# A change to a kernel

A Trainium2 kernel in Tile. Each change is traced through the code before it is run; then its result is given, and at the end why.

## The inputs

From the reference program:

~~~python
D_MODEL = 1024
BATCH = 1
SEQ = 2048
DEPTH = 1
DEC_BATCH = 8
DEC_SEQ = 4
PAST_LEN = 16384
PAGE_SIZE = 128
D_ATT = D_MODEL // 2
N_HEADS_ATT = 8
HEAD_DIM_ATT = D_ATT // N_HEADS_ATT
D_MLSTM = D_MODEL - D_ATT
N_HEADS_MLSTM = 4
HEAD_DIM_MLSTM = D_MLSTM // N_HEADS_MLSTM
D_MIX = D_ATT + D_MLSTM
ROT_DIM = HEAD_DIM_ATT // 4
ROPE_THETA = 500000.0
DILATED_PATTERNS = ((128, 1), (512, 4), (2048, 16))
MAX_WINDOW = 2048
ATT_BLOCK = 128
CONV_WIDTH = 4
MLSTM_CHUNK = 128
EPS = 1e-6
NEG_INF = -1e30
SPLIT_SIZES = (D_ATT, D_ATT, D_ATT, D_ATT,
               D_MLSTM, D_MLSTM, D_MLSTM, D_MLSTM, D_MLSTM, N_HEADS_MLSTM, N_HEADS_MLSTM)
N_IN = sum(SPLIT_SIZES)
kernel_name = 'hymba_dilated_attn_mlstm_decode_step'
_drawn_inputs = setup_inputs
def setup_inputs(seed: int = 0) -> dict:
    key = jax.random.key(seed)
    ks = jax.random.split(key, 20)
    win_buf = min(MAX_WINDOW, PAST_LEN)
    nrm = lambda k, shp: jax.random.normal(k, shp, dtype=jnp.float32)
    return {
        'x_prompt': nrm(ks[0], (BATCH, SEQ, D_MODEL)),
        'x_sample': nrm(ks[1], (DEC_BATCH, DEC_SEQ, D_MODEL)),
        'cache_win_k': nrm(ks[2], (DEPTH, DEC_BATCH, win_buf, N_HEADS_ATT, HEAD_DIM_ATT)),
        'cache_win_v': nrm(ks[3], (DEPTH, DEC_BATCH, win_buf, N_HEADS_ATT, HEAD_DIM_ATT)),
        'state_conv': nrm(ks[4], (DEPTH, DEC_BATCH, CONV_WIDTH - 1, 2 * D_MLSTM)),
        'state_C': 0.1 * nrm(ks[5], (DEPTH, DEC_BATCH, N_HEADS_MLSTM, HEAD_DIM_MLSTM, HEAD_DIM_MLSTM)),
        'state_n': 0.1 * nrm(ks[6], (DEPTH, DEC_BATCH, N_HEADS_MLSTM, HEAD_DIM_MLSTM)),
        'state_m': 0.5 * nrm(ks[7], (DEPTH, DEC_BATCH, N_HEADS_MLSTM)),
        'norm_g': 1.0 + 0.02 * nrm(ks[8], (DEPTH, D_MODEL)),
        'w_in': nrm(ks[9], (DEPTH, D_MODEL, N_IN)) * D_MODEL ** -0.5,
        'conv_w': nrm(ks[10], (DEPTH, CONV_WIDTH, 2 * D_MLSTM)) * CONV_WIDTH ** -0.5,
        'conv_b': 0.02 * nrm(ks[11], (DEPTH, 2 * D_MLSTM)),
        'b_i': 0.1 * nrm(ks[12], (DEPTH, N_HEADS_MLSTM)),
        'b_f': jnp.linspace(3.0, 6.0, N_HEADS_MLSTM, dtype=jnp.float32)[None] + 0.1 * nrm(ks[13], (DEPTH, N_HEADS_MLSTM)),
        'mlstm_norm_g': 1.0 + 0.02 * nrm(ks[14], (DEPTH, D_MLSTM)),
        'w_out': nrm(ks[15], (DEPTH, D_MIX, D_MODEL)) * D_MIX ** -0.5,
        'final_norm_g': 1.0 + 0.02 * nrm(ks[16], (D_MODEL,)),
    }
def setup_inputs(seed=0):
    import zlib
    import numpy as np
    out = dict(_drawn_inputs(seed))
    spreads = {}
    factors = {}
    for name, (base, spread) in spreads.items():
        noise = np.random.default_rng([zlib.crc32(name.encode()), seed]).standard_normal(out[name].shape)
        drawn = base * np.exp(spread * noise) if base else spread * noise
        out[name] = __import__('jax').numpy.asarray(drawn.astype(out[name].dtype))
    for name, factor in factors.items():
        out[name] = (out[name] * factor).astype(out[name].dtype)
    return out
~~~

## The kernel

This version passes the check below. Parts that the changes do not touch are left out, as marked.

~~~python
import math
from contextlib import ExitStack
import numpy as np
import concourse.bass as bass
import concourse.bass_isa as bass_isa
import concourse.tile as tile
from concourse import mybir
F32 = mybir.dt.float32
I32 = mybir.dt.int32
F16 = mybir.dt.float16
BF16 = mybir.dt.bfloat16
AF = mybir.ActivationFunctionType
# ... lines 13 to 16 left out
P = 128
S = 2048
NT = S // P
D = 1024
KT = D // P
HA = 8
DA = 64
HB = 4
NB = 8
NTOK = 4
NS = NB * NTOK
WB = 2048
EPS = 1e-6
BIG = 3.0e38
XSC = 1024.0
USC = 2.0 ** -19
PBIAS = 14.0 * math.log(2.0)
KLN = -0.5 * math.log(128.0)
# ... lines 35 to 52 stand in the diff
        nc.vector.tensor_reduce(mx[:, j:j + 1], w, AX.XY, ALU.max, apply_absolute_value=True)
        wf.append(w)
    ar = G.small.tile([P, 1], F32, tag="war", name="war")
    am = G.small.tile([P, 1], F32, tag="wam", name="wam")
    nc.vector.tensor_tensor(am, mx[:, 0:1], mx[:, 1:2], ALU.max)
    nc.gpsimd.partition_all_reduce(ar, am, P, bass_isa.ReduceOp.max)
    nc.vector.tensor_scalar(ar, ar, 1e-15, 2.0 ** -14, ALU.max, ALU.mult)
    sc = G.small.tile([P, 1], F32, tag="wsc", name="wsc")
# ... lines 61 to 70 stand in the diff
        xl = x16[:, 1, kt, tok]
        nc.tensor.matmul(ps, lhsT=xh, rhs=hi[:, kt, cols], start=kt == 0, stop=False)
        nc.tensor.matmul(ps, lhsT=xh, rhs=lo[:, kt, cols], start=False, stop=False)
        nc.tensor.matmul(ps, lhsT=xl, rhs=hi[:, kt, cols], start=False, stop=kt == KT - 1)
def norm_columns(G, pool, pp, xf, x16, n, tag="", other=None):
    nc = G.nc
    sq = pool.tile([P, 4, n], F32, tag="sq" + tag, name="sq")
    if other is None:
# ... lines 79 to 82 left out
    nc.vector.tensor_tensor(sq[:, 0:2], sq[:, 0:2], sq[:, 2:4], ALU.add)
# ... lines 84 to 98 stand in the diff
def rope(nc, pool, u, rc, rs, n):
# ... lines 100 to 106 left out
def sample_matmuls(nc, ps, xd, hi, lo, cols):
    for kt in range(KT):
        x = xd[:, kt].rearrange("p a t -> p (a t)")
        nc.tensor.matmul(ps, lhsT=x, rhs=hi[:, kt, cols], start=kt == 0, stop=False)
        nc.tensor.matmul(ps, lhsT=x, rhs=lo[:, kt, cols], start=False, stop=kt == KT - 1)
def sample_sum(G, pool, out, ps, sc, n, tag="dhalf"):
    nc = G.nc
    t = pool.tile([P, 512], F32, tag=tag, name="dhalf")[:NS]
    nc.scalar.activation(t[:, :n], ps[NS:2 * NS, :n], AF.Copy, scale=sc[NS:2 * NS])
    a, b = ps[0:NS, :n], t[:, :n]
# ... lines 117 to 122 stand in the diff
        nc = G.nc
        t = lambda n, shape: pool.tile(shape, F32, tag=n, name=n)
        self.sc = t("d_sc", [P, 3, NB, NTOK, HA])
# ... lines 126 to 137 left out
    def project(self, j, hi, lo):
        G, nc, pool = self.G, self.G.nc, self.pool
        ps = self.pp.tile([P, 512], F32, tag="proj", name="ps_dp", bufs=4)
        sample_matmuls(nc, ps[:2 * NS], G.xd, hi, lo, slice(0, 512))
        inv = G.wainv[:, j:j + 1]
        if j < 3:
            dst = self.u[:, j]
# ... lines 145 to 155 left out
    def new_rows(self):
        G, nc, O = self.G, self.G.nc, self.O
        for j, n in ((1, "s_win_k"), (2, "s_win_v")):
            nc.gpsimd.dma_start(out=O[n][:, WB - NTOK:, :], in_=G.ds_scr[j].rearrange("(b t) e -> b t e", t=NTOK))
# ... lines 160 to 162 left out
        mask = self.c32[:, 0:4].unsqueeze(2).broadcast_to([NS, NTOK, HA])
        nc.vector.tensor_tensor(self.sn, self.sn, mask, ALU.add)
        mn = self.pool.tile([NS, HA], F32, tag="d_mn", name="d_mn")
        nc.vector.tensor_reduce(mn, self.sn.rearrange("p s h -> p h s"), AX.X, ALU.max)
# ... lines 167 to 180 stand in the diff
            nc.sync.dma_start(out=t[:, 0], in_=src)
        else:
            dil = (1, 4, 16)[a]
            src = src[WB - P * dil:].rearrange("(p r) e -> p r e", r=dil)
            nc.sync.dma_start(out=t, in_=src[:, 0:NTOK, :])
        return t
    def scores(self, b):
        G, nc = self.G, self.G.nc
        qb = self.pool.tile([P, NTOK, 512], F32, tag="d_qb", name="d_qb")
        nc.sync.dma_start(out=qb.rearrange("p t e -> p (t e)"),
                          in_=G.ds_scr[0].rearrange("(b t) e -> b (t e)", t=NTOK)[b].partition_broadcast(P))
# ... lines 192 to 200 left out
    def softmax(self):
        G, nc, pool = self.G, self.G.nc, self.pool
        sc = self.sc.rearrange("p a b t h -> p a (b t h)")
# ... lines 204 to 216 left out
        ps = self.pp.tile([P, 512], F32, tag="misc", name="ps_den")
# ... lines 218 to 256 left out
    def finish(self):
        G, nc = self.G, self.G.nc
        v = self.rep(2)
        vv = v.rearrange("p s (h d) -> p (s h) d", d=DA)
        nc.vector.tensor_tensor(vv, vv, self.sn.rearrange("p s h -> p (s h)").unsqueeze(2).broadcast_to([NS, NTOK * HA, DA]), ALU.mult)
# ... lines 262 to 265 left out
        nc.vector.tensor_tensor(vh, vh, self.rden.unsqueeze(2).broadcast_to([NS, HA, DA]), ALU.mult)
        nc.sync.dma_start(out=G.as_scr, in_=v[:, 0])
# ... lines 268 to 281 stand in the diff
        x16s = {}
        def xprep(g):
            xf = pool.tile([P, KT, 256], F32, tag="xf", name="xf")
            nc.sync.dma_start(out=xf, in_=I["xT"].rearrange("(kt p) t -> p kt t", p=P)[:, :, g * 256:(g + 1) * 256])
            x16 = pool.tile([P, 2, KT, 256], F16, tag="x16", name="x16", bufs=2)
            norm_columns(G, pool, pp, xf, x16, 256, other=x16[:, 1].rearrange("p k t -> p (k t)").bitcast(F32).rearrange("p (k t) -> p k t", k=4))
            nc.gpsimd.dma_start(out=G.x_scr[g], in_=x16.rearrange("p a k t -> p (a k t)"))
            x16s[g] = x16
        def tile_a(i):
            x16 = x16s[i // 2]
            tok = slice((i % 2) * P, (i % 2 + 1) * P)
            rows = slice(i * P, (i + 1) * P)
# ... lines 294 to 326 left out
            for j in range(2):
                nc.vector.tensor_scalar(z[:, j], ps[3 + j], G.wainv[:, 3 + j:4 + j], 0.5, ALU.mult, ALU.mult)
            nc.sync.dma_start(out=G.z_scr[rows, :], in_=z.rearrange("p a c -> p (a c)"))
            pg = pp.tile([P, 512], F32, tag="misc", name="ps_g")
            token_matmuls(nc, pg[:, :8], x16, tok, ghi, glo, slice(0, 8))
            nc.vector.tensor_scalar(G.gates[:, :, i], pg[:, :8], ginv, None, ALU.mult)
        xs = pool.tile([P, KT, NS], F32, tag="xs", name="xs")
        xprep(0)
        nc.sync.dma_start(out=xs, in_=I["xsT"].rearrange("(kt p) t -> p kt t", p=P))
        norm_columns(G, pool, pp, xs, G.xd.rearrange("p k a t -> p a k t"), NS, tag="s")
# ... lines 337 to 345 stand in the diff
        nc.vector.tensor_scalar(G.cqk, G.cqk, DA ** -0.5, None, ALU.mult)
        for i in range(NT):
# ... lines 348 to 350 left out
            if i == 1:
                for j in range(5):
                    SA.project(j, hi[j], lo[j])
                pg = pp.tile([P, 512], F32, tag="misc", name="ps_gs")
# ... lines 355 to 361 stand in the diff
                    SA.softmax()
            elif i >= 8:
                SA.values(i - 8)
        SA.finish()
def phase_gates(G, I, O):
    nc, tc = G.nc, G.tc
    with ExitStack() as st:
        pool = st.enter_context(tc.tile_pool(name="gt", bufs=1))
        pp = st.enter_context(tc.tile_pool(name="gp", bufs=1, space=PSUM))
# ... lines 371 to 379 left out
        nc.scalar.activation(ab, ab, AF.Exp, scale=-1.0)
        nc.scalar.activation(ab, ab, AF.Ln, bias=1.0)
        nc.vector.scalar_tensor_tensor(lf, f_t, 0.0, ab, ALU.min, ALU.subtract)
        R = 64
        ps = pt()
        nc.tensor.transpose(out=ps[:R, 0:P], in_=ic.rearrange("p h c -> p (h c)"), identity=G.idf)
        nc.tensor.transpose(out=ps[:R, P:2 * P], in_=lf.rearrange("p h c -> p (h c)"), identity=G.idf)
        io, lo, b, a, cm = (t(n, [R, P]) for n in ("gio", "glo2", "gb", "ga", "gcm"))
# ... lines 388 to 412 left out
        nc.scalar.activation(dec, mpc, AF.Exp, bias=nml)
        nc.vector.tensor_tensor(mi, b, M[:, 0], ALU.add)
        en, w = t("gen", [R, P]), t("gw", [R, P])
        nc.scalar.activation(en, mi, AF.Exp, scale=-1.0)
        nc.vector.tensor_scalar(a, a, KLN, None, ALU.add)
        nc.scalar.activation(w, a, AF.Exp, bias=nml)
# ... lines 419 to 421 left out
        for j, src in enumerate((a, w, en)):
# ... lines 423 to 425 left out
def sample_gates(G, I, O):
    nc, tc = G.nc, G.tc
    with ExitStack() as st:
# ... lines 429 to 438 left out
        nc.scalar.activation(ab, ab, AF.Exp, scale=-1.0)
        nc.scalar.activation(ab, ab, AF.Ln, bias=1.0)
        nc.vector.scalar_tensor_tensor(il[:, 4:8], f, 0.0, ab, ALU.min, ALU.subtract)
        ps = pp.tile([P, 512], F32, tag="gs", name="ps_gs1")
# ... lines 443 to 458 left out
        rows = t("rows", [HB, 2, NS])
# ... lines 460 to 468 left out
        nc.scalar.activation(en, m, AF.Exp, scale=-1.0)
# ... lines 470 to 473 left out
        for j, src in enumerate((a, w, en)):
# ... lines 475 to 477 left out
def phase_b(G, I, O):
    nc, tc = G.nc, G.tc
    with ExitStack() as st:
        pool = st.enter_context(tc.tile_pool(name="b", bufs=2))
        G.mask = pool.tile([P, 2 * P], F32, tag="mask", name="mask", bufs=1)
# ... lines 483 to 487 left out
        def loads(pr):
            L = Ctx()
            L.q = pool.tile([P, NT, 2, 2 * DA], F16, tag="qn", name="qn", bufs=1)
            L.k = pool.tile([P, NT, 2, 3 * DA], F16, tag="kn", name="kn", bufs=1)
            for dst, src in ((L.q, G.q_scr), (L.k, G.k_scr)):
                nc.sync.dma_start(out=dst.rearrange("p i h e -> p i (h e)"), in_=src[pr].rearrange("(i p) e -> p i e", p=P))
            L.v = [pool.tile([P, 16, 2, 130], F16, tag=f"v{j}", name=f"v{j}", bufs=1) for j in range(3)]
            vs = G.v_scr[pr]
            nc.sync.dma_start(out=L.v[2].rearrange("p s h e -> p (s h e)"), in_=vs.rearrange("(u r) e -> u (r e)", r=16))
            nc.sync.dma_start(out=L.v[1].rearrange("p (b r) h e -> p b (r h e)", b=4), in_=vs.rearrange("(b u r) e -> u b (r e)", b=4, r=4))
            nc.sync.dma_start(out=L.v[0].rearrange("p s h e -> p s (h e)"), in_=vs.rearrange("(i p) e -> p i e", p=P))
            L.o = [pool.tile([P, 16, 2, ROW], F32, tag=f"o{j}", name=f"o{j}", bufs=1) for j in range(3)]
            return L
        def stacks(L, h):
            dst = [pool.tile([P, S], F16, tag=f"st{j}", name=f"st{j}") for j in range(3)]
# ... lines 503 to 514 left out
        def units(st):
            out = []
            s16 = [x.rearrange("p (u r) -> p u r", r=16) for x in st]
            s4 = [x.rearrange("p (u r) -> p u r", r=4) for x in st]
            def unit(a, slot, v, r, b, chunks):
                keys = slice((b + 1 - len(chunks)) * P, (b + 1) * P)
                own = slice(b * P, (b + 1) * P)
                if r is None:
                    out.append((a, slot, v[0][:, own], [x[:, keys] for x in v[1:]], chunks))
                else:
                    out.append((a, slot, v[0][:, own, r], [x[:, keys, r] for x in v[1:]], chunks))
            for r in range(16):
                unit(2, r, s16, r, 0, (r,))
            for b in range(4):
                for r in range(4):
                    unit(1, b * 4 + r, s4, r, b, (r,) if b == 0 else ((b - 1) * 4 + r, b * 4 + r))
            for b in range(16):
                unit(0, b, st, None, b, (0,) if b == 0 else (b - 1, b))
            return out
        def batches(us):
            cur, width = [], 0
            for u in us:
                w = P * len(u[4])
                if width + w > 512:
                    yield cur
                    cur, width = [], 0
                cur.append(u)
                width += w
            yield cur
# ... lines 544 to 548 left out
        def flush(L, h, ob):
# ... lines 550 to 554 left out
            nc.scalar.activation(L.o[a][:, s0:s0 + n, h, 0:65], ob.ps[:, :n, :], AF.Copy)
            ob.reset()
# ... lines 557 to 563 stand in the diff
                    n = P * len(vc)
# ... lines 565 to 569 left out
                sc = pool.tile([P, 512], F32, tag="sc", name="sc", bufs=3)
                nm = pool.tile([P, 4], F32, tag="nm", name="nm", bufs=3)
                pr = pool.tile([P, 512], F32, tag="pr", name="pr", bufs=3)
                for j, (u, (x, n)) in enumerate(zip(batch, off)):
                    m = L.o[u[0]][:, u[1], h, 65:66]
# ... lines 575 to 580 stand in the diff
                th = pool.tile([P, 512], F16, tag="th", name="th", bufs=3)
                tl = pool.tile([P, 512], F16, tag="tl", name="tl", bufs=3)
                nc.scalar.activation(th[:, :w], tp[:, :w], AF.Copy)
                nc.vector.tensor_tensor(tl[:, :w], tp[:, :w], th[:, :w], ALU.subtract)
                c = 0
                for (a, s, q, k, vc) in batch:
                    if ob.items and (ob.items[0][0] != a or len(ob.items) == 7):
                        flush(L, h, ob)
                    if ob.ps is None:
# ... lines 590 to 600 left out
            flush(L, h, ob)
        for pr in range(4):
            L = loads(pr)
            for h in range(2):
                head(L, h)
            f = [x.rearrange("p s h e -> p s (h e)") for x in L.o]
            A = G.att_scr
# ... lines 608 to 618 stand in the diff
        nc.vector.scalar_tensor_tensor(t, t, -0.5, v, ALU.mult, ALU.mult)
        nc.vector.scalar_tensor_tensor(y, t, 1.5, y, ALU.add, ALU.mult)
# ... lines 621 to 638 stand in the diff
        nc.vector.tensor_scalar(cw, cw, 0.5, None, ALU.mult)
        gn = one.tile([P, 512], F32, tag="gn", name="gn")
        nc.sync.dma_start(out=gn, in_=I["mlstm_norm_g"].partition_broadcast(P))
        fg = one.tile([P, D], F32, tag="fg", name="fg")
        nc.sync.dma_start(out=fg, in_=I["final_norm_g"].partition_broadcast(P))
        tail = one.tile([P, 8, 3], F32, tag="tail", name="tail")
# ... lines 645 to 661 stand in the diff
                ps = proj()[:, :256]
                for kt in range(KT):
                    nc.tensor.matmul(ps, lhsT=hi[w][:, kt, cols], rhs=x16[:, 0, kt], start=kt == 0, stop=False)
                    nc.tensor.matmul(ps, lhsT=hi[w][:, kt, cols], rhs=x16[:, 1, kt], start=False, stop=False)
                    nc.tensor.matmul(ps, lhsT=lo[w][:, kt, cols], rhs=x16[:, 0, kt], start=False, stop=kt == KT - 1)
                pre = pool.tile([P, 259], F32, tag="pre", name="pre", bufs=2)
                nc.vector.tensor_copy(pre[:, 0:3], tail[:, ct])
                nc.scalar.activation(pre[:, 3:], ps, AF.Copy, scale=inv[:, w:w + 1])
                nc.vector.tensor_copy(tail[:, ct], pre[:, 256:259])
                d = pool.tile([P, 256], F32, tag="cd", name="cd", bufs=2)
                nc.vector.tensor_scalar(d, pre[:, 0:256], cw[:, ct, 0:1], cw[:, ct, 4:5], ALU.mult, ALU.add)
                for j in range(1, 4):
                    nc.vector.scalar_tensor_tensor(d, pre[:, j:j + 256], cw[:, ct, j:j + 1], d, ALU.mult, ALU.add)
# ... lines 675 to 684 stand in the diff
            token_matmuls(nc, ps, x16, tok, hi[2], lo[2], slice(0, 512))
            nc.scalar.activation(v[:, :, 0:128], ps.rearrange("p (h d) -> p h d", h=HB), AF.Copy, scale=inv[:, 2:3])
            og = pool.tile([P, HB, P], F32, tag="og", name="og", bufs=2)
# ... lines 688 to 701 stand in the diff
                pt = pp.tile([P, 1024], F16, tag="yt", name="ps_yt", bufs=1)
                for kt in range(KT):
                    nc.tensor.transpose(out=pt[:, kt * P:(kt + 1) * P], in_=src[:, kt * P:(kt + 1) * P], identity=G.idh)
                if j:
# ... lines 706 to 719 stand in the diff
            ym = G.small.tile([P, 2], F32, tag="ym", name="ym")[:n]
            nc.vector.tensor_reduce(ym[:, 0:1], y, AX.X, ALU.max, apply_absolute_value=True)
            nc.vector.tensor_scalar(ym[:, 0:1], ym[:, 0:1], 1e-15, 2.0 ** -14, ALU.max, ALU.mult)
            nc.vector.reciprocal(ym[:, 1:2], ym[:, 0:1])
            yh = pool.tile([P, D], F16, tag="yh", name="yh")[:n]
            yl = pool.tile([P, D], F16, tag="yl", name="yl")[:n]
            nc.scalar.activation(yh, y, AF.Copy, scale=ym[:, 1:2])
            nc.vector.scalar_tensor_tensor(yl, y, ym[:, 1:2], yh, ALU.mult, ALU.subtract)
            return ym, yh, yl
        def final_norm(x, junk, out, n):
            ss = G.small.tile([P, 1], F32, tag="fss", name="fss")[:n]
            nc.scalar.activation(junk.bitcast(BF16), x, AF.Square, accum_out=ss)
            rs = rsqrt(nc, G.small, ss, 1.0 / D, 1, n, tag="fr")
            nc.vector.scalar_tensor_tensor(x, x, rs, fg[:n], ALU.mult, ALU.mult)
            nc.sync.dma_start(out=out, in_=x)
# ... lines 735 to 741 stand in the diff
            nc.vector.scalar_tensor_tensor(t4, nq, -1.0, nq, ALU.mult, ALU.max)
# ... lines 743 to 749 left out
            r = rsqrt(nc, G.small, ss, 1.0 / P, HB, n, tag="mr")
# ... lines 751 to 763 stand in the diff
            ps = pp.tile([P, 512], F32, tag="st", name="ps_st")
            pk = pp.tile([P, 512], F32, tag="st", name="ps_kt")
            for h in range(HB):
                nc.scalar.activation(Mb[:, h], Mb[:, h], AF.Exp, scale=-1.0, bias=G.gcols[:, 0, h * NT + c:h * NT + c + 1])
                nc.tensor.matmul(ps[:, h * P:(h + 1) * P], lhsT=qk[4 + h][:, tok], rhs=qk[h][:, tok], start=True, stop=True)
            for h in range(HB):
                nc.tensor.transpose(out=pk[:, h * P:(h + 1) * P], in_=qk[4 + h][:, tok], identity=G.idf)
            W = pool.tile([P, 512], F32, tag="W", name="W")
            nc.vector.tensor_tensor(W, ps, Mb.rearrange("p h t -> p (h t)"), ALU.mult)
            kw = pool.tile([P, HB, P], F32, tag="kw", name="kw")
# ... lines 774 to 779 left out
            for a in range(2):
                pn = pp.tile([P, 2, 129], F32, tag="num", name="ps_num", bufs=3)
                for j in range(2):
                    h = 2 * a + j
                    nc.tensor.matmul(pn[:, j], lhsT=W[:, h * P:(h + 1) * P], rhs=v[:, h], start=True, stop=c == 0)
                    if c:
                        nc.tensor.matmul(pn[:, j], lhsT=qi[:, h], rhs=Co[:, h], start=False, stop=True)
                nc.vector.tensor_copy(nq[:, 2 * a:2 * a + 2], pn[:, :, 128])
                nc.vector.scalar_tensor_tensor(hs[:, 2 * a:2 * a + 2], og[:, 2 * a:2 * a + 2], 1.0, pn[:, :, 0:128], ALU.add, ALU.mult)
                pc = pp.tile([P, 2, 129], F32, tag="num", name="ps_C", bufs=3)
                for j in range(2):
                    h = 2 * a + j
                    nc.tensor.matmul(pc[:, j], lhsT=kw[:, h], rhs=v[:, h], start=True, stop=True)
                    if c:
                        nc.vector.scalar_tensor_tensor(Cn[:, h], Co[:, h], G.decay[:, h * NT + c:h * NT + c + 1], pc[:, j], ALU.mult, ALU.add)
                    else:
                        nc.vector.tensor_copy(Cn[:, h], pc[:, j])
# ... lines 797 to 806 stand in the diff
            nc.vector.tensor_tensor(M, A[:, 0, :, 65], A[:, 1, :, 65], ALU.max)
            nc.vector.tensor_tensor(M, M, A[:, 2, :, 65], ALU.max)
            nc.vector.tensor_tensor(w, A[:, :, :, 65], M.unsqueeze(1).broadcast_to([P, 3, HA]), ALU.subtract)
            nc.scalar.activation(w, w, AF.Exp)
            nc.vector.tensor_tensor(wd, w, A[:, :, :, 64], ALU.mult)
            nc.vector.tensor_tensor(M, wd[:, 0], wd[:, 1], ALU.add)
            nc.vector.tensor_tensor(M, M, wd[:, 2], ALU.add)
            nc.vector.reciprocal(M, M)
            nc.vector.tensor_scalar(M, M, G.isc[:, 2:3], None, ALU.mult)
            nc.vector.tensor_tensor(w, w, M.unsqueeze(1).broadcast_to([P, 3, HA]), ALU.mult)
            t = A[:, :, :, 0:DA]
            for a in range(3):
                eng = nc.vector if a == 0 else nc.gpsimd
                eng.tensor_tensor(t[:, a], t[:, a], w[:, a].unsqueeze(2).broadcast_to([P, HA, DA]), ALU.mult)
            nc.vector.tensor_tensor(t[:, 0], t[:, 0], t[:, 1], ALU.add)
# ... lines 822 to 829 stand in the diff
                return (T, U)[k][:rows, at[k] - n:at[k]]
            pre = cut(0, 8 * NB * 7).rearrange("p (c b j) -> p c b j", c=8, b=NB)
            d = cut(0, 8 * NS).rearrange("p (c r) -> p c r", c=8)
            th = cut(0, 8 * NS).rearrange("p (c r) -> p c r", c=8)
            qk = cut(0, 8 * NS).rearrange("p (c r) -> p c r", c=8)
            kz = cut(0, 512, NS)
            C = [cut(1, HB * 129).rearrange("p (h e) -> p h e", h=HB) for _ in range(2)]
            Dm = cut(1, HB * NS, NS).rearrange("p (h t) -> p h t", h=HB)
            W = cut(1, HB * NS, NS).rearrange("p (h t) -> p h t", h=HB)
            qi = cut(1, HB * NS).rearrange("p (h t) -> p h t", h=HB)
            sn = [cut(1, NB * HB).rearrange("p (b h) -> p b h", h=HB) for _ in range(2)]
# ... lines 841 to 851 left out
            ps = pp.tile([P, 8, 2 * NS], F32, tag="st", name="ps_dqk")
# ... lines 853 to 872 left out
            v = pool.tile([P, HB, 129], F32, tag="cv", name="dv", bufs=2)[:NS]
# ... lines 874 to 877 left out
            og = pool.tile([P, HB, P], F32, tag="og", name="dog", bufs=2)[:NS]
# ... lines 879 to 885 left out
            ps = pp.tile([P, 512], F32, tag="st", name="ps_ds")
            pk = pp.tile([P, 512], F32, tag="st", name="ps_dk")
# ... lines 888 to 893 left out
            kw = pool.tile([P, HB, P], F32, tag="kw", name="dkw")[:NS]
# ... lines 895 to 909 left out
                    pc = pp.tile([P, 2, 129], F32, tag="st", name="ps_dC")
# ... lines 911 to 918 left out
            gz = pool.tile([P, 2, 512], F32, tag="gz", name="dgz")[:NS]
# ... lines 920 to 924 left out
            for a in range(2):
                nc.vector.tensor_copy(nq[:, 2 * a:2 * a + 2], pn[a][:NS, :, 128])
                nc.vector.scalar_tensor_tensor(hs[:, 2 * a:2 * a + 2], og[:, 2 * a:2 * a + 2], 1.0, pn[a][:NS, :, 0:128], ALU.add, ALU.mult)
            head_norm(hs, nq, G.scols[:, 2], gz[:, 1], y, kw, NS)
            att = pool.tile([P, HB, P], F32, tag="kw", name="datt")[:NS].rearrange("p h d -> p (h d)")
            nc.sync.dma_start(out=att, in_=G.as_scr)
            nc.vector.tensor_tensor(y[:, 0:512], att, gz[:, 0], ALU.mult)
            return y
        def sample_out(y):
            ym, yh, yl = split_y(y, NS)
            yt = pool.tile([P, KT, 2, NS], F16, tag="yt", name="dyt")
            pt = pp.tile([P, KT, 2, NS], F16, tag="yt", name="ps_dyt", bufs=1)
            for j, src in enumerate((yh, yl)):
# ... lines 938 to 971 stand in the diff
        G.k_scr = dram.tile([4, S, 384], F16, tag="k_scr", name="k_scr")
        G.v_scr = dram.tile([4, S, 260], F16, tag="v_scr", name="v_scr")
# ... lines 974 to 979 stand in the diff
        G.dm_scr = dram.tile([2, NS, HA], F32, tag="dm_scr", name="dm_scr")
        G.sg_scr = dram.tile([2, HB, NS], F32, tag="sg_scr", name="sg_scr")
        G.sd_scr = dram.tile([HB, NB], F32, tag="sd_scr", name="sd_scr")
        G.g_scr = dram.tile([2, 64, P], F32, tag="g_scr", name="g_scr")
        G.d_scr = dram.tile([64, 1], F32, tag="d_scr", name="d_scr")
        def cst(name, shape, dt=F32):
            return const.tile(shape, dt, tag=name, name=name)
        def load(name, shape, src=None):
# ... lines 988 to 999 stand in the diff
        G.xd = cst("xd", [P, KT, 2, NS], F16)
        G.gates_s = cst("gates_s", [NS, 8])
        G.scols = cst("scols", [NS, 3, HB])
        G.sdec = cst("sdec", [P, HB * NB])
        G.gcols = cst("gcols", [P, 3, 64])
        G.decay = cst("decay", [P, 64])
        G.gbias = cst("gbias", [P, 8])
        for j, n in enumerate(("b_i", "b_f")):
            nc.sync.dma_start(out=G.gbias[:, 4 * j:4 * j + 4], in_=I[n].partition_broadcast(P))
        G.idf = load("c_id", [P, P])
        G.idh = cst("idh", [P, P], F16)
        nc.vector.tensor_copy(G.idh, G.idf)
        nc.scalar.preload_act_table_set("natural_log_exp_and_others")
# ... lines 1013 to 1026 stand in the diff
    "0x1.0000000000000p+0", "0x1.8d275e0000000p-3", "0x1.3411900000000p-5", "0x1.ddee9c0000000p-8",
    "0x1.72ba440000000p-10", "0x1.1f91f00000000p-12", "0x1.be21880000000p-15", "0x1.5a0f4e0000000p-17")]
def _rope_table(pos):
    inv = np.array(_INV_FREQ, np.float32)
    ang = pos.astype(np.float32)[:, None] * inv[None, :]
    c, s = np.cos(ang), np.sin(ang)
    return np.concatenate([c, c, -s, s], axis=1).astype(np.float32)
def constants():
    rp = _rope_table(np.arange(S)).reshape(NT, P, 32).transpose(1, 0, 2)
    t = np.arange(P)
    prev = np.where(t[:, None] <= t[None, :], 0.0, -BIG)
# ... lines 1038 to 1043 left out
    sidx, tok = np.arange(NTOK)[None, :], (r % NTOK)[:, None]
# ... lines 1045 to 1074 left out
OUTS = {
# ... lines 1076 to 1090 left out
def kernel(**inputs):
# ... lines 1092 to 1095 left out
    I = {n: nc.dram_tensor(n, a.shape, mybir.dt.from_np(a.dtype), kind="ExternalInput").ap() for n, a in arrays.items()}
    O = {n: nc.dram_tensor(n, s, F32, kind="ExternalOutput").ap() for n, s in OUTS.items()}
# ... lines 1098 to 1117 left out
~~~

## The check

Each version is built for the chip and then run in the instruction-level simulator with its race detector on. The run must end, and the outputs must be finite and agree with the reference within bounds. A version can fail by a data race, a semaphore race, a deadlock, NaN or inf, wrong values, a read of memory that it has not written, or a refusal by the build. The simulator fills memory that was never written with NaN and refuses most reads of bytes that still belong to an earlier tile. Tile gives a tile its slot at its first write; tiles of one tag take their slots in the order in which the code first writes them, while other ready work may be reordered; a deadlock over slots is found when the kernel is built.

## Change 1, to the kernel above

~~~diff
--- before.py
+++ after.py
@@ -35,18 +35,18 @@
 ROW = 66
 class Ctx:
     pass
-def weights(G, hi, lo, inv, src, n, g=None, rowscale=1.0 / XSC):
+def weights(G, pool, inv, src, n, g=None, rowscale=1.0 / XSC, sb=None, dst=None):
     nc = G.nc
     mx = G.small.tile([P, 2], F32, tag="wmx", name="wmx")
     half = KT // 2
     wf = []
     for j in range(2):
-        w = G.wpool.tile([P, half, n], F32, tag="wf", name="wf")
+        w = pool.tile([P, half, n], F32, tag="wf", name="wf", bufs=2)
         nc.sync.dma_start(out=w, in_=src[:, j * half:(j + 1) * half, :])
         if g is not None:
             for kt in range(half):
                 gk = g[:, j * half + kt:j * half + kt + 1]
-                if kt % 2:
+                if kt % 2 or sb is None:
                     nc.gpsimd.tensor_scalar(w[:, kt, :], w[:, kt, :], gk, 0.0, ALU.mult, ALU.add)
                 else:
                     nc.scalar.activation(w[:, kt, :], w[:, kt, :], AF.Copy, scale=gk)
@@ -61,10 +61,16 @@
     nc.vector.reciprocal(sc, ar)
     nc.vector.tensor_scalar(inv, ar, rowscale, None, ALU.mult)
     for j in range(2):
-        h, l = hi[:, j * half:(j + 1) * half, :], lo[:, j * half:(j + 1) * half, :]
-        nc.scalar.activation(h, wf[j], AF.Copy, scale=sc)
+        ks = slice(j * half, (j + 1) * half)
+        if sb is None:
+            t = pool.tile([P, 2, half, n], F16, tag="wst", name="wst")
+        else:
+            t = sb[:, :, ks]
+        nc.scalar.activation(t[:, 0], wf[j], AF.Copy, scale=sc)
         for kt in range(half):
-            nc.vector.scalar_tensor_tensor(l[:, kt], wf[j][:, kt], sc, h[:, kt], ALU.mult, ALU.subtract)
+            nc.vector.scalar_tensor_tensor(t[:, 1, kt], wf[j][:, kt], sc, t[:, 0, kt], ALU.mult, ALU.subtract)
+        if dst is not None:
+            nc.sync.dma_start(out=dst[:, :, ks], in_=t)
 def token_matmuls(nc, ps, x16, tok, hi, lo, cols):
     for kt in range(KT):
         xh = x16[:, 0, kt, tok]
@@ -84,15 +90,7 @@
     nc.vector.tensor_tensor(sq[:, 0], sq[:, 0], sq[:, 1], ALU.add)
     ps = pp.tile([P, 512], F32, tag="misc", name="ps_ss")
     nc.tensor.matmul(ps[:, :n], lhsT=G.ones, rhs=sq[:, 0], start=True, stop=True)
-    v = pool.tile([P, n], F32, tag="nv" + tag, name="nv")
-    y = pool.tile([P, n], F32, tag="ny" + tag, name="ny")
-    t = pool.tile([P, n], F32, tag="nt" + tag, name="nt")
-    nc.vector.tensor_scalar(v, ps[:, :n], 1.0 / D, EPS, ALU.mult, ALU.add)
-    nc.scalar.activation(t, v, AF.Ln)
-    nc.scalar.activation(y, t, AF.Exp, scale=-0.5, bias=G.lnx)
-    nc.vector.tensor_tensor(t, y, y, ALU.mult)
-    nc.vector.scalar_tensor_tensor(t, t, -0.5 / (XSC * XSC), v, ALU.mult, ALU.mult)
-    nc.vector.scalar_tensor_tensor(y, t, 1.5, y, ALU.add, ALU.mult)
+    y = rsqrt(nc, pool, ps[:, :n], 1.0 / (D * XSC * XSC), n, tag="n" + tag, eps=EPS / (XSC * XSC))
     nc.vector.tensor_tensor(xf, xf, y.unsqueeze(1).broadcast_to([P, KT, n]), ALU.mult)
     nc.scalar.activation(x16[:, 0], xf, AF.Copy)
     nc.vector.tensor_tensor(x16[:, 1], xf, x16[:, 0], ALU.subtract)
@@ -117,6 +115,11 @@
     if len(out.shape) == 3:
         a, b = (x.rearrange("p (h d) -> p h d", h=out.shape[1]) for x in (a, b))
     nc.vector.scalar_tensor_tensor(out, a, sc[0:NS], b, ALU.mult, ALU.add)
+def bulk(G, n, after):
+    with G.tc.issue_after(after.ins):
+        for _ in range(min(n, len(G.bulk))):
+            dst, src = G.bulk.pop(0)
+            G.nc.gpsimd.dma_start(out=dst, in_=src)
 class SampleAttention:
     def __init__(self, G, I, O, pool, pp):
         self.G, self.I, self.O, self.pool, self.pp = G, I, O, pool, pp
@@ -167,14 +170,14 @@
         nc.sync.dma_start(out=G.dm_scr[0], in_=mn)
     def rep(self, j):
         G, nc = self.G, self.G.nc
-        r = self.pool.tile([P, NTOK, 512], F32, tag="d_kv", name="d_rep", bufs=3)[:NS]
+        r = self.pool.tile([P, NTOK, 512], F32, tag="d_kv", name="d_rep", bufs=2)[:NS]
         src = G.ds_scr[j].rearrange("(b t) e -> b (t e)", t=NTOK)
         for b in range(NB):
             nc.sync.dma_start(out=r[b * NTOK:(b + 1) * NTOK].rearrange("p t e -> p (t e)"), in_=src[b].partition_broadcast(NTOK))
         return r
     def piece(self, name, b, a):
         nc = self.G.nc
-        t = self.pool.tile([P, NTOK, 512], F32, tag="d_kv", name="d_kv", bufs=3)
+        t = self.pool.tile([P, NTOK, 512], F32, tag="d_kv", name="d_kv", bufs=2)
         src = self.I[name][b]
         if a == 0:
             src = src[WB - P:]
@@ -268,14 +271,15 @@
 def phase_a(G, I, O):
     nc, tc = G.nc, G.tc
     wv = I["w_in"].rearrange("(kt p) c -> p kt c", p=P)
+    wo = I["w_out"].rearrange("(kt p) c -> p kt c", p=P)
     with ExitStack() as st:
         wa = st.enter_context(tc.tile_pool(name="wa", bufs=1))
         pool = st.enter_context(tc.tile_pool(name="a", bufs=1))
         pp = st.enter_context(tc.tile_pool(name="ap", bufs=2, space=PSUM))
-        hi = [wa.tile([P, KT, 512], F16, tag=f"hi{j}", name=f"wahi{j}") for j in range(5)]
-        lo = [wa.tile([P, KT, 512], F16, tag=f"lo{j}", name=f"walo{j}") for j in range(5)]
-        ghi = wa.tile([P, KT, 8], F16, tag="ghi", name="ghi")
-        glo = wa.tile([P, KT, 8], F16, tag="glo", name="glo")
+        wp = [wa.tile([P, 2, KT, 512], F16, tag=f"wa{j}", name=f"wa{j}") for j in range(5)]
+        hi, lo = [w[:, 0] for w in wp], [w[:, 1] for w in wp]
+        wg = wa.tile([P, 2, KT, 8], F16, tag="wg", name="wg")
+        ghi, glo = wg[:, 0], wg[:, 1]
         G.rope_p = wa.tile([P, NT, 32], F32, tag="rope_p", name="rope_p")
         nc.sync.dma_start(out=G.rope_p, in_=I["c_rope_p"])
         ginv = wa.tile([P, 1], F32, tag="ginv", name="ginv")
@@ -337,9 +341,9 @@
         SA = SampleAttention(G, I, O, pool, pp)
         for j in range(5):
             c0 = j * 512 if j < 4 else 4096
-            weights(G, hi[j], lo[j], G.wainv[:, j:j + 1], wv[:, :, c0:c0 + 512], 512, G.gcol)
+            weights(G, pool, G.wainv[:, j:j + 1], wv[:, :, c0:c0 + 512], 512, G.gcol, sb=wp[j])
             if j == 0:
-                weights(G, ghi, glo, ginv, wv[:, :, 4608:4616], 8, G.gcol)
+                weights(G, pool, ginv, wv[:, :, 4608:4616], 8, G.gcol, sb=wg)
                 xprep(1)
         nc.vector.tensor_scalar(G.isc, G.wainv, XSC * 512.0, None, ALU.mult)
         nc.vector.tensor_tensor(G.cqk, G.isc[:, 0:1], G.isc[:, 1:2], ALU.mult)
@@ -355,7 +359,13 @@
                 sample_matmuls(nc, pg[:2 * NS, :8], G.xd, ghi, glo, slice(0, 8))
                 sample_sum(G, pool, G.gates_s, pg, ginv, 8)
                 SA.new_rows()
-            elif 2 <= i <= 7:
+            if 3 <= i <= 8:
+                j = i - 3
+                if j < 4:
+                    weights(G, pool, G.cinv[:, j:j + 1], wv[:, :, 2048 + j * 512:2560 + j * 512], 512, G.gcol, dst=G.w_scr[j])
+                else:
+                    weights(G, pool, G.cinv[:, j:j + 1], wo[:, :, (j - 4) * 512:(j - 3) * 512], 512, None, rowscale=1.0, dst=G.w_scr[j])
+            if 2 <= i <= 7:
                 for b in ((2 * i - 4, 2 * i - 3) if i < 4 else (i,)):
                     SA.scores(b)
                 if i == 7:
@@ -557,7 +567,7 @@
         def head(L, h):
             st = stacks(L, h)
             ob = Obank()
-            for batch in batches(units(st)):
+            for nb, batch in enumerate(batches(units(st))):
                 sp = pps.tile([P, 512], F32, tag="s", name="ps_s")
                 off, w = [], 0
                 for (a, s, q, k, vc) in batch:
@@ -575,6 +585,9 @@
                     nc.vector.tensor_tensor_reduce(sc[:, x:x + n], sp[:, x:x + n], G.mask[:, 2 * P - n:], G.cqk, -BIG, ALU.add, ALU.max, m)
                     nc.vector.tensor_scalar(nm[:, j:j + 1], m, -1.0, PBIAS, ALU.mult, ALU.add)
                     nc.scalar.activation(pr[:, x:x + n], sc[:, x:x + n], AF.Exp, bias=nm[:, j:j + 1])
+                if nb in (3, 9, 15):
+                    beat = pool.tile([P, 1], F32, tag="beat", name="beat")
+                    bulk(G, 1, nc.gpsimd.tensor_copy(beat, nm[:, 0:1]))
                 tp = ppt.tile([P, 512], F32, tag="t", name="ps_t")
                 for c in range(w // P):
                     nc.tensor.transpose(out=tp[:, c * P:(c + 1) * P], in_=pr[:, c * P:(c + 1) * P], identity=G.idf)
@@ -608,11 +621,11 @@
             nc.sync.dma_start(out=A[2, pr].rearrange("(u s) e -> u s e", s=16), in_=f[2])
             nc.sync.dma_start(out=A[1, pr].rearrange("(b u r) e -> u b (r e)", b=4, r=4), in_=f[1].rearrange("p (b r) e -> p b (r e)", b=4))
             nc.sync.dma_start(out=A[0, pr].rearrange("(i p) e -> p i e", p=P), in_=f[0])
-def rsqrt(nc, pool, x, mul, n, rows=P, tag="rq"):
+def rsqrt(nc, pool, x, mul, n, rows=P, tag="rq", eps=EPS):
     v = pool.tile([P, n], F32, tag=tag + "v", name=tag + "v")[:rows]
     y = pool.tile([P, n], F32, tag=tag + "y", name=tag + "y")[:rows]
     t = pool.tile([P, n], F32, tag=tag + "t", name=tag + "t")[:rows]
-    nc.vector.tensor_scalar(v, x, mul, EPS, ALU.mult, ALU.add)
+    nc.vector.tensor_scalar(v, x, mul, eps, ALU.mult, ALU.add)
     nc.vector.tensor_scalar(y.bitcast(I32), v.bitcast(I32), -0.5, float(0x5F3759DF), ALU.mult, ALU.add)
     for _ in range(3):
         nc.vector.tensor_tensor(t, y, y, ALU.mult)
@@ -621,18 +634,14 @@
     return y
 def phase_c(G, I, O):
     nc, tc = G.nc, G.tc
-    wv = I["w_in"].rearrange("(kt p) c -> p kt c", p=P)
-    wo = I["w_out"].rearrange("(kt p) c -> p kt c", p=P)
     with ExitStack() as st:
-        wb = st.enter_context(tc.tile_pool(name="wb", bufs=1))
         pool = st.enter_context(tc.tile_pool(name="c", bufs=1))
         one = st.enter_context(tc.tile_pool(name="c1", bufs=1))
         pp = st.enter_context(tc.tile_pool(name="cp", bufs=2, space=PSUM))
-        hi = [wb.tile([P, KT, 512], F16, tag=f"bhi{j}", name=f"wbhi{j}") for j in range(4)]
-        lo = [wb.tile([P, KT, 512], F16, tag=f"blo{j}", name=f"wblo{j}") for j in range(4)]
-        ohi = [wb.tile([P, KT, 512], F16, tag=f"ohi{j}", name=f"wohi{j}") for j in range(2)]
-        olo = [wb.tile([P, KT, 512], F16, tag=f"olo{j}", name=f"wolo{j}") for j in range(2)]
-        inv = one.tile([P, 8], F32, tag="binv", name="binv")
+        wo = [one.tile([P, 2, KT, 512], F16, tag=f"wo{j}", name=f"wo{j}") for j in range(2)]
+        hi, lo = [w[:, 0] for w in G.wb], [w[:, 1] for w in G.wb]
+        ohi, olo = [w[:, 0] for w in wo], [w[:, 1] for w in wo]
+        inv = G.cinv
         hinv = one.tile([P, 4], F32, tag="bhinv", name="bhinv")
         cw = one.tile([P, 8, 5], F32, tag="cw", name="cw")
         nc.sync.dma_start(out=cw, in_=I["conv"])
@@ -645,17 +654,17 @@
         nc.vector.memset(tail, 0.0)
         big = one.tile([P, P], F32, tag="big", name="big")
         nc.sync.dma_start(out=big, in_=I["c_causal"])
-        for j in range(4):
-            weights(G, hi[j], lo[j], inv[:, j:j + 1], wv[:, :, 2048 + j * 512:2560 + j * 512], 512, G.gcol)
-            nc.vector.tensor_scalar(hinv[:, j:j + 1], inv[:, j:j + 1], 0.5, None, ALU.mult)
+        nc.vector.tensor_scalar(hinv, inv[:, 0:4], 0.5, None, ALU.mult)
         for j in range(2):
-            weights(G, ohi[j], olo[j], inv[:, 5 + j:6 + j], wo[:, :, j * 512:(j + 1) * 512], 512, None, rowscale=1.0)
+            nc.sync.dma_start(out=wo[j], in_=G.w_scr[4 + j])
         state = {}
         def proj():
             return pp.tile([P, 512], F32, tag="proj", name="ps_c")
-        def group(g):
+        def x_load(g):
             x16 = pool.tile([P, 2, KT, 256], F16, tag="cx", name="cx", bufs=2)
             nc.sync.dma_start(out=x16.rearrange("p a k t -> p (a k t)"), in_=G.x_scr[g])
+            return x16
+        def qk_project(x16):
             qk = [pool.tile([P, 256], F32, tag=f"qk{ct}", name=f"qk{ct}") for ct in range(8)]
             for ct in range(8):
                 w, cols = ct // 4, slice((ct % 4) * P, (ct % 4 + 1) * P)
@@ -675,10 +684,24 @@
                 th = pool.tile([P, 256], F32, tag="cth", name="cth", bufs=2)
                 nc.scalar.activation(th, d, AF.Tanh)
                 nc.vector.scalar_tensor_tensor(qk[ct], th, 1.0, d, ALU.add, ALU.mult)
-            for i in range(2):
-                token_tile(2 * g + i, x16, qk, slice(i * P, (i + 1) * P))
-        def token_tile(c, x16, qk, tok):
+            return qk
+        def loads(c):
             rows = slice(c * P, (c + 1) * P)
+            T = Ctx()
+            T.z = pool.tile([P, 2, 512], F32, tag="z", name="z")
+            nc.sync.dma_start(out=T.z.rearrange("p a c -> p (a c)"), in_=G.z_scr[rows, :])
+            gr = G.g_scr.rearrange("a (h c) t -> a c h t", h=HB)
+            T.Mb = pool.tile([P, HB, P], F32, tag="Mb", name="Mb")
+            nc.sync.dma_start(out=T.Mb, in_=gr[0, c].partition_broadcast(P))
+            if c:
+                T.qi = pool.tile([P, HB, P], F32, tag="qi", name="qi")
+                nc.sync.dma_start(out=T.qi, in_=gr[1, c].partition_broadcast(P))
+            T.A = pool.tile([P, 3, HA, ROW], F32, tag="wf", name="A", bufs=2)
+            nc.sync.dma_start(out=T.A.rearrange("p a (r h) e -> p (a r) (h e)", r=4), in_=G.att_scr.rearrange("a r t e -> t (a r) e")[rows])
+            T.x = pool.tile([P, D], F32, tag="xn", name="xn", bufs=2)
+            nc.sync.dma_start(out=T.x, in_=I["x"][rows, :])
+            return T
+        def vo_project(x16, tok):
             v = pool.tile([P, HB, 129], F32, tag="cv", name="cv", bufs=2)
             nc.vector.memset(v[:, :, 128:129], 1.0)
             ps = proj()
@@ -688,14 +711,16 @@
             ps = proj()
             token_matmuls(nc, ps, x16, tok, hi[3], lo[3], slice(0, 512))
             nc.scalar.activation(og.rearrange("p h d -> p (h d)"), ps, AF.Tanh, scale=hinv[:, 3:4])
-            z = pool.tile([P, 2, 512], F32, tag="z", name="z")
-            nc.sync.dma_start(out=z.rearrange("p a c -> p (a c)"), in_=G.z_scr[rows, :])
+            return v, og
+        def gated(c, T, qk, tok, v, og):
             gz = pool.tile([P, 2, 512], F32, tag="gz", name="gz")
-            gates(z, gz, gn)
-            sz, gz = gz[:, 0], gz[:, 1]
+            bulk(G, 3, gates(T.z, gz, gn))
             y = pool.tile([P, D], F32, tag="y", name="y")
-            mlstm(c, qk, tok, v, og, gz, y)
-            merge(c, sz, y)
+            merge(T.A, gz[:, 0], y)
+            mlstm(c, T, qk, tok, v, og, gz[:, 1], y)
+            return y
+        def project_out(c, T, y):
+            rows = slice(c * P, (c + 1) * P)
             ym, yh, yl = split_y(y, P)
             yt = pool.tile([P, 2, KT, P], F16, tag="yt", name="yt")
             for j, src in enumerate((yh, yl)):
@@ -706,14 +731,13 @@
                     nc.vector.tensor_copy(yt[:, j].rearrange("p k t -> p (k t)"), pt)
                 else:
                     nc.scalar.activation(yt[:, j].rearrange("p k t -> p (k t)"), pt, AF.Copy)
-            x = pool.tile([P, D], F32, tag="xn", name="xn")
-            nc.sync.dma_start(out=x, in_=I["x"][rows, :])
+            x = T.x
             for j in range(2):
                 ps = proj()
                 token_matmuls(nc, ps, yt, slice(0, P), ohi[j], olo[j], slice(0, 512))
                 cs = slice(j * 512, (j + 1) * 512)
                 yi = G.small.tile([P, 1], F32, tag="yi", name="yi")
-                nc.vector.tensor_tensor(yi, ym[:, 0:1], inv[:, 5 + j:6 + j], ALU.mult)
+                nc.vector.tensor_tensor(yi, ym[:, 0:1], inv[:, 4 + j:5 + j], ALU.mult)
                 nc.vector.scalar_tensor_tensor(x[:, cs], ps, yi, x[:, cs], ALU.mult, ALU.add)
             final_norm(x, yh, O["y_prompt"][rows, :], P)
         def split_y(y, n):
@@ -735,7 +759,7 @@
         def gates(z, gz, gn):
             nc.scalar.activation(gz, z, AF.Tanh)
             nc.vector.scalar_tensor_tensor(gz, gz, 1.0, z, ALU.add, ALU.mult)
-            nc.gpsimd.tensor_tensor(gz[:, 1], gz[:, 1], gn, ALU.mult)
+            return nc.gpsimd.tensor_tensor(gz[:, 1], gz[:, 1], gn, ALU.mult)
         def head_norm(hs, nq, en, gz, y, junk, n):
             t4 = G.small.tile([P, HB], F32, tag="t4", name="t4")[:n]
             ss = G.small.tile([P, HB], F32, tag="s4", name="s4")[:n]
@@ -751,13 +775,10 @@
             nc.vector.tensor_tensor(r, r, nq, ALU.mult)
             for h in range(HB):
                 nc.vector.scalar_tensor_tensor(y[:, 512 + h * P:512 + (h + 1) * P], hs[:, h], r[:, h:h + 1], gz[:, h * P:(h + 1) * P], ALU.mult, ALU.mult)
-        def mlstm(c, qk, tok, v, og, gz, y):
-            gr = G.g_scr.rearrange("a (h c) t -> a c h t", h=HB)
-            Mb = pool.tile([P, HB, P], F32, tag="Mb", name="Mb")
-            nc.sync.dma_start(out=Mb, in_=gr[0, c].partition_broadcast(P))
-            qi = pool.tile([P, HB, P], F32, tag="qi", name="qi")
+        def mlstm(c, T, qk, tok, v, og, gz, y):
+            Mb = T.Mb
             if c:
-                nc.sync.dma_start(out=qi, in_=gr[1, c].partition_broadcast(P))
+                qi = T.qi
                 for h in range(HB):
                     nc.gpsimd.tensor_tensor(qi[:, h], qi[:, h], qk[h][:, tok], ALU.mult)
             nc.gpsimd.tensor_tensor(Mb, Mb, big.unsqueeze(1).broadcast_to([P, HB, P]), ALU.add)
@@ -797,10 +818,7 @@
             state["C"] = Cn
             en = G.gcols[:, 2].rearrange("p (h c) -> p h c", h=HB)[:, :, c]
             head_norm(hs, nq, en, gz, y, W.rearrange("p (h t) -> p h t", h=HB), P)
-        def merge(c, sz, y):
-            rows = slice(c * P, (c + 1) * P)
-            A = pool.tile([P, 3, HA, ROW], F32, tag="A", name="A")
-            nc.sync.dma_start(out=A.rearrange("p a (r h) e -> p (a r) (h e)", r=4), in_=G.att_scr.rearrange("a r t e -> t (a r) e")[rows])
+        def merge(A, sz, y):
             M = G.small.tile([P, HA], F32, tag="aM", name="aM")
             w = G.small.tile([P, 3, HA], F32, tag="aw", name="aw")
             wd = G.small.tile([P, 3, HA], F32, tag="awd", name="awd")
@@ -822,8 +840,8 @@
             nc.vector.tensor_tensor(t[:, 0], t[:, 0], t[:, 2], ALU.add)
             nc.vector.tensor_tensor(y[:, 0:512].rearrange("p (h d) -> p h d", d=DA), t[:, 0], sz.rearrange("p (h d) -> p h d", d=DA), ALU.mult)
         def sample_mlstm():
-            T = G.wpool.tile([P, KT // 2, 512], F32, tag="wf", name="dT").rearrange("p a c -> p (a c)")
-            U = G.wpool.tile([P, KT // 2, 512], F32, tag="wf", name="dU").rearrange("p a c -> p (a c)")
+            T = pool.tile([P, KT // 2, 512], F32, tag="wf", name="dT", bufs=2).rearrange("p a c -> p (a c)")
+            U = pool.tile([P, KT // 2, 512], F32, tag="wf", name="dU", bufs=2).rearrange("p a c -> p (a c)")
             at = [0, 0]
             def cut(k, n, rows=P):
                 at[k] += n
@@ -938,34 +956,51 @@
                 for kt in range(KT):
                     nc.tensor.transpose(out=pt[:, kt, j], in_=src[:, kt * P:(kt + 1) * P], identity=G.idh[:NS, :NS])
             nc.vector.tensor_copy(yt, pt)
-            x = pool.tile([P, D], F32, tag="xn", name="dx")[:NS]
+            x = pool.tile([P, D], F32, tag="xn", name="dx", bufs=2)[:NS]
             nc.sync.dma_start(out=x, in_=I["xs"])
             for j in range(2):
                 ps = proj()
                 sample_matmuls(nc, ps[:2 * NS], yt, ohi[j], olo[j], slice(0, 512))
                 cs = slice(j * 512, (j + 1) * 512)
                 yi = G.small.tile([P, 1], F32, tag="yi", name="dyi")
-                nc.vector.tensor_tensor(yi[:NS], ym[:, 0:1], inv[:NS, 5 + j:6 + j], ALU.mult)
+                nc.vector.tensor_tensor(yi[:NS], ym[:, 0:1], inv[:NS, 4 + j:5 + j], ALU.mult)
                 t = pool.tile([P, 512], F32, tag="W", name="dh2")[:NS]
                 nc.scalar.activation(t, ps[NS:2 * NS], AF.Copy)
                 nc.vector.tensor_tensor(t, t, ps[:NS], ALU.add)
                 nc.vector.scalar_tensor_tensor(x[:, cs], t, yi[:NS], x[:, cs], ALU.mult, ALU.add)
             final_norm(x, yh, O["y_sample"], NS)
-        ys = sample_mlstm()
-        sample_out(ys)
-        for g in range(8):
-            group(g)
+        x16, nxt = x_load(0), None
+        prev = None
+        for c in range(NT):
+            tok = slice((c % 2) * P, (c % 2 + 1) * P)
+            if c % 2 == 0:
+                if c:
+                    x16 = nxt
+                qk = qk_project(x16)
+            v, og = vo_project(x16, tok)
+            if c % 2 == 0 and c + 2 < NT:
+                nxt = x_load(c // 2 + 1)
+            if c == 0:
+                ys = sample_mlstm()
+                sample_out(ys)
+                L = loads(0)
+            if prev is not None:
+                project_out(*prev)
+            y = gated(c, L, qk, tok, v, og)
+            prev = (c, L, y)
+            if c + 1 < NT:
+                L = loads(c + 1)
+        project_out(*prev)
         nc.sync.dma_start(out=O["p_convT"], in_=tail.rearrange("p a b -> p (a b)"))
         C = state["C"]
         nc.sync.dma_start(out=O["p_C"].rearrange("h d e -> d h e"), in_=C[:, :, 0:128])
         nc.sync.dma_start(out=O["p_nT"], in_=C[:, :, 128])
-def body(tc, I, O, stage=9, dbg=None):
+def body(tc, I, O, dbg=None):
     nc = tc.nc
     G = Ctx()
     G.nc, G.tc = nc, tc
     with ExitStack() as st:
         const = st.enter_context(tc.tile_pool(name="const", bufs=1))
-        G.wpool = st.enter_context(tc.tile_pool(name="wstage", bufs=2))
         G.small = st.enter_context(tc.tile_pool(name="small", bufs=2))
         dram = st.enter_context(tc.tile_pool(name="scr", bufs=1, space=DRAM))
         G.q_scr = dram.tile([4, S, 256], F16, tag="q_scr", name="q_scr")
@@ -974,6 +1009,7 @@
         G.z_scr = dram.tile([S, 1024], F32, tag="z_scr", name="z_scr")
         G.x_scr = dram.tile([8, P, 2 * KT * 256], F16, tag="x_scr", name="x_scr")
         G.att_scr = dram.tile([3, 4, S, 2 * ROW], F32, tag="att_scr", name="att_scr")
+        G.w_scr = dram.tile([6, P, 2, KT, 512], F16, tag="w_scr", name="w_scr")
         G.ds_scr = dram.tile([3, NS, 512], F32, tag="ds_scr", name="ds_scr")
         G.zs_scr = dram.tile([NS, 1024], F32, tag="zs_scr", name="zs_scr")
         G.as_scr = dram.tile([NS, 512], F32, tag="as_scr", name="as_scr")
@@ -988,12 +1024,14 @@
             t = cst(name, shape)
             nc.sync.dma_start(out=t, in_=I[name] if src is None else src)
             return t
+        rows = (WB - NTOK) // 4
+        G.bulk = [(O["s_win_" + n][b, j * rows:(j + 1) * rows], I["cache_win_" + n][b, NTOK + j * rows:NTOK + (j + 1) * rows])
+                  for b in range(NB) for n in ("k", "v") for j in range(4)]
         G.ones = cst("ones", [P, P])
         nc.vector.memset(G.ones, 1.0)
-        G.lnx = cst("lnx", [P, 1])
-        nc.vector.memset(G.lnx, math.log(XSC))
         G.gcol = load("norm_g", [P, KT])
         G.wainv = cst("wainv", [P, 5])
+        G.cinv = cst("cinv", [P, 6])
         G.isc = cst("isc", [P, 5])
         G.cqk = cst("cqk", [P, 1])
         G.gates = cst("gates", [P, 8, NT])
@@ -1013,14 +1051,12 @@
         phase_a(G, I, O)
         phase_gates(G, I, O)
         sample_gates(G, I, O)
-        for b in range(NB):
-            for n in ("k", "v"):
-                nc.gpsimd.dma_start(out=O["s_win_" + n][b, 0:WB - NTOK], in_=I["cache_win_" + n][b, NTOK:])
-        nc.scalar.preload_act_table_set("exp_and_others")
-        if stage >= 2:
-            phase_b(G, I, O)
-        if stage >= 3:
-            phase_c(G, I, O)
+        wb = st.enter_context(tc.tile_pool(name="wb", bufs=1))
+        G.wb = [wb.tile([P, 2, KT, 512], F16, tag=f"wb{j}", name=f"wb{j}") for j in range(4)]
+        for j in range(4):
+            nc.sync.dma_start(out=G.wb[j], in_=G.w_scr[j])
+        phase_b(G, I, O)
+        phase_c(G, I, O)
         if dbg:
             dbg(G, O)
 _INV_FREQ = [float.fromhex(v) for v in (
~~~

### Trace

1. Hunks in order.
- `weights`: stages through the caller's pool (`wf`, bufs 2), writes `sb` or a staging tile `wst`, and optionally stores to `dst`.
- `norm_columns`: Ln/Exp replaced by `rsqrt` with a scaled eps.
- `bulk`: pops cache copies and issues them on gpsimd.
- `rep`/`piece`: tag `d_kv` goes from 3 slots to 2.
- `phase_a`: joined hi/lo tiles; phase C weights prepared at i = 3..8 into `w_scr`.
- `head`: `beat` tile plus `bulk` at nb 3, 9, 15.
- `rsqrt`: eps parameter.
- `phase_c`: weights from `G.wb` and `w_scr`; `inv` is `G.cinv`; tile work split into loads, projections, gated part and output; tag `wf` now also holds `A`; `xn` has 2 slots; merge runs before mlstm.
- `body`: `w_scr`, bulk list, `cinv`, pool `wb`; drops `lnx`, `wstage` and one table preload.

2. `weights`, shapes. `t = sb[:, :, ks]` on [P, 2, 8, 512] gives [P, 2, 4, 512], so `t[:, 0]` matches `wf[j]`. For `wg` the width is 8 on both sides. `dst[:, :, ks]` on `w_scr[j]` = [P, 2, 8, 512] matches `wst` [P, 2, 4, 512]. j = 0 uses kt 0..3 and j = 1 uses kt 4..7, so all of `w_scr[j]` is written. Both `wf` tiles are live together, and there are two slots. The single `wst` is written, stored and released before the second half is written. The call at i+1 starts after the previous readers in code order. No cycle.

3. Engine legality in `weights`. With `sb is None` every row goes to `nc.gpsimd.tensor_scalar(w[:, kt, :], ..., gk, 0.0, ...)`, all in SBUF, a form already issued for odd kt. For `wo` g is None. `t` is fp16 in SBUF for the ScalarE and VectorE writes, so no PSUM write rule applies. The store on sync does not cast: F16 to F16.

4. `norm_columns`. Is the scale right? v = ss/(1024·2^20) + 1e-6/2^20 = (ss/1024 + 1e-6)/2^20, and 1/sqrt(v) = 1024/sqrt(ss/1024 + 1e-6), the old XSC-scaled value. v is near 1e-6, a normal float, so the bit seed in `y.bitcast(I32)` works and three Newton steps remain. Newton: t = y², then −0.5·t·v, then (t + 1.5)·y. y² near 1e6 is finite. The PSUM operand is the only tensor input of that `tensor_scalar`, in fp32. Tags become `nv`, `ny`, `nt` and `nsv`, `nsy`, `nst`. The values agree.

5. `G.lnx` is removed; its printed reader was the removed Exp. No other printed line names it.

6. `d_kv` with two slots. `rep` and `piece` each allocate one 8 KiB tile. `finish` holds `rep(2)`. `new_rows` and the bodies of `scores` and `values` are partly left out. If one of them kept three tiles live before the first was released, the build would find a slot deadlock. Nothing printed shows three live at once; q for scores has its own tag `d_qb`. The point stays open, but without a finding.

7. Phase A space. `wstage` took 2·8192 and is gone; pool `a` gains `wf` 2·8192 and `wst` 2·4·512·2 = 8192; `d_kv` gives back 8192. Joined tiles keep the same bytes. The net growth is only `cinv` less `lnx`, a few bytes.

8. Phase A loop. The new block is a separate `if 3 <= i <= 8`, then `if 2 <= i <= 7 ... elif i >= 8`. At i = 1 the projections and `SA.new_rows()` run; at i = 3, j = 0 reads columns 2048..2559; at i = 6, j = 3 reads 3584..4095; i = 7 and 8 read `wo` columns 0..511 and 512..1023. `SA.values(i - 8)` still gets 0..7. `cinv[:, 0..5]` is fully written before phase C.

9. `G.wb`. Pool `wb` opens after phase A's ExitStack closes, and `G.wb[j]` is loaded from `w_scr[j]`. `w_scr` is a DRAM tile, so the store-to-load dependency is tracked and waits on full completion; the Trainium skill says queue order alone does not order a dependent DMA.

10. Phase B space in bytes per partition: `wb` 4·16384 = 65536; mask 1024; q 8192; k 12288; v 3·8320 = 24960; o 3·8448 = 25344; `st` 6·4096 = 24576; sc and pr 12288; th and tl 6144; nm and beat tiny. The sum is about 180,400, against about 212,992 usable. Printed constants are a few KiB. Lines 503 to 514 are left out, but over 24 KiB remains.

11. `beat`. `nm[:, 0:1]` is written by the vector `tensor_scalar` with j = 0 in every batch, before the gpsimd copy, and both are in SBUF. Do nb 3, 9 and 15 exist? 16 units of 128 make 4 batches, 4 units of 128 make 1, 12 of 256 make 6, then 128+256 makes 1, and 14 of 256 make 7. The total is 19, indices 0..18. Each head gives 3 copies, 8 heads give 24.

12. Bulk coverage. rows = 2044/4 = 511; four pieces cover 0..2043, reading 4..2047. The list has 8·2·4 = 64 entries. Phase C pops 3 per tile: 24 + 3·13 = 63 after c = 12, and c = 13 pops the last; `min` handles the empty list. `new_rows` writes rows 2044..2047, so nothing overlaps. `gates` now returns its gpsimd instruction, so `issue_after` gets a Pool instruction, and the edge points from earlier to later code. No cycle.

13. Phase C slots, first trips. c = 0: `x_load(0)` takes cx slot 0, `nxt` slot 1. c = 2: x16 = `nxt`, and the new `nxt` takes slot 0, last read by `vo_project` at c = 1. c = 12 loads group 7; c = 14 uses it and loads none. `qk0..7` are rewritten at c = 2 after `gated(1)`, their last reader, in code order.

14. `cv` and `og` have 2 slots: v0, then the sample's tile, then v1 on the slot that is released first. Sample work does not need v0 released. `wf`: dT and dU, then A(0) after the sample code, A(1) after that. `xn`: dx, x(0), x(1); x(2) is loaded after `project_out(0)` and `project_out(1)` at c = 2 already precedes it. Single-slot `z`, `Mb`, `qi` are reloaded after `gated(c)` has read them. `y(c)` is read by `project_out(c)` before `gated(c+1)` writes y. No hold-and-wait.

15. c = 0 and `qi`: `loads(0)` does not set it, and the printed reads sit under `if c`. Merge before mlstm: merge writes y[0:512], `head_norm` writes y[512:], with no common input altered. `sz` is `gz[:, 0]`, the other half `gz[:, 1]`.

16. Indices. `inv[:, 4 + j]` matches `cinv[:, j]` with j = 4, 5 from phase A. `hinv` is built from columns 0..3. Last trip: c = 15 does `project_out(14)`, gates 15, and the closing `project_out(*prev)` writes rows 1920..2047.

17. Phase C space: `wb` 64 KiB and `wo` 32 KiB equal the old 96 KiB; `wf` 16 KiB replaces `wstage`; tag `A` (6336) goes, `xn` gains 4096. The total falls. PSUM tags are unchanged.

18. Removed preload of `exp_and_others`: phase C uses Tanh. The Trainium skill says a back-end pass places a load before each activation that needs one, so this costs time. Exp in phase B is in the set already loaded.

19. Weighing: no fault follows from the printed lines. The riskiest new access is the reuse of single-slot tiles and `w_scr` across the pipelined phase C; it closes on `prev = (c, L, y)` with `project_out(*prev)` before the next `gated`. The residual risk is `d_kv` with two slots in unseen bodies. The forecast is a pass.

Verdict before the run: it passes the check (chance of passing: 83 in 100).

### Result

The version passed the check.

## Why change 1 passed

A near version deadlocked:

~~~text
DeadlockException: Deadlock detected!
Tile cv_11863 (needed by I-11864, InstMemset from kernel.py::706) is waiting for a slot of tag 'cv' (without tag= or offset=, a tile's tag is its name) of pool 'c' (bufs=2); all of that tag's slots are held by cv_11233, dv_11470.
Tile dU_11291 (needed by I-11297, InstMemset from kernel.py::868) is waiting for a slot of tag 'wf' of pool 'c' (bufs=2); all of that tag's slots are held by A_10925, dT_11290.
Tile dz_11703 (needed by I-11705, InstDMACopy from kernel.py::938) is waiting for a slot of tag 'z' of pool 'c' (bufs=1); all of that tag's slots are held by z_10921.
[cut]
~~~

From that version to this one:

~~~diff
--- before.py
+++ after.py
@@ -971,5 +971,4 @@
             final_norm(x, yh, O["y_sample"], NS)
         x16, nxt = x_load(0), None
-        L = loads(0)
         prev = None
         for c in range(NT):
@@ -984,6 +983,6 @@
             if c == 0:
                 ys = sample_mlstm()
-            if c == 2:
                 sample_out(ys)
+                L = loads(0)
             if prev is not None:
                 project_out(*prev)
~~~

Tag `wf` of pool `c` has two slots, and `sample_mlstm` needs both at once for `dT` and `dU`. Here `L = loads(0)` stands after `sample_mlstm()` and `sample_out(ys)`, so `T.A` is first written when the sample's tiles come before it. `z` has one slot and is likewise first used by the sample's `dz`.

The near version called `loads(0)` before the loop. Its message shows `dU_11291` waiting while `A_10925` and `dT_11290` hold `wf`, and `dz_11703` waiting for `z_10921`. Those holders cannot leave: `z` is read by `gates(T.z, gz, gn)` in `gated(0)`, which writes a `gz` tile, and the one-slot tag `gz` goes first to `dgz`, whose own input is `dz`, inferred from its name and the message since those lines are left out. `A` is last read by `merge` beside `gz[:, 0]`. `cv_11863` waits behind `cv_11233` and `dv_11470` as a consequence.

The rule is from the statement of the check: a slot is given at first write, and tiles of one tag are first written in code order. The near version also left `sample_out(ys)` at `c == 2`, keeping the sample's `y` alive past `gated(0)`. Its allocation is left out, and moving only one of the two was not run. The deadlock is found at build time, so nothing reached a chip.

The trace in hindsight. The forecast was right. Step 14 decided it: `wf` goes to `dT` and `dU`, then `A(0)` "after the sample code". It did not ask the same of `dz` against `z(0)`, and step 19 credited `prev = (c, L, y)` instead of the place of `L = loads(0)`.

One false phrase, in step 14: "project_out(1) at c=2 already precedes it". x(2) is loaded by `loads(c + 1)` at the end of c = 1, so `project_out(1)` follows it; the slot it needs is x(0)'s, freed by `project_out(0)` at c = 1.

Step 6 rested on left-out bodies; the pass settles that two `d_kv` slots suffice for the build and simulator.

To carry over. When loads are hoisted ahead of other work that shares their tags, list each shared tag's first writes in code order, and check that no early tile holds a slot until a reader that itself waits, by data or by the order of a tag, for work that needs that slot.
